# A change to a kernel

A Trainium2 kernel in Tile. Each change is traced through the code before it is run; then its result is given, and at the end why.

## The inputs

From the reference program:

~~~python
D_MODEL = 1024
BATCH = 1
SEQ = 512
DEPTH = 2
GRID_W = 64
NA_HEADS = 8
NA_HEAD_DIM = 64
NA_WIN_ROWS = 8
NA_WIN_COLS = 16
NA_W = NA_HEADS * NA_HEAD_DIM
RET_HEADS = 4
RET_QK_DIM = 128
RET_V_DIM = 256
RET_CHUNK = 128
RET_QK_W = RET_HEADS * RET_QK_DIM
RET_V_W = RET_HEADS * RET_V_DIM
ROPE_BASE = 10000.0
IN_SIZES = (NA_W, NA_W, NA_W, RET_QK_W, RET_QK_W, RET_V_W, RET_V_W, D_MODEL, D_MODEL)
IN_SPLITS = tuple(int(s) for s in np.cumsum(IN_SIZES)[:-1])
D_IN = int(sum(IN_SIZES))
D_FF = 2816
CONV_W = 3
PLE_DIM = 256
LN_EPS = 1e-5
GN_EPS = 1e-6
DEEPNORM_ALPHA = (2.0 * DEPTH) ** 0.25
DEEPNORM_BETA = (8.0 * DEPTH) ** -0.25
kernel_name = "hybrid_na2d_retention_deepnorm_encoder"
_drawn_inputs = setup_inputs
def setup_inputs(seed: int = 0) -> dict:
    key = jax.random.key(seed)
    ks = jax.random.split(key, 20)
    f32 = jnp.float32
    nrm = lambda k, shape: jax.random.normal(k, shape, f32)
    beta = DEEPNORM_BETA
    col_scale = np.ones((D_IN,), np.float32)
    col_scale[2 * NA_W:3 * NA_W] = beta
    v0 = 3 * NA_W + 2 * RET_QK_W
    col_scale[v0:v0 + RET_V_W] = beta
    gam = 1.0 - 2.0 ** (-5.0 - np.arange(RET_HEADS))
    base_logit = jnp.asarray(np.log(gam / (1.0 - gam)), f32)
    return {
        "x": nrm(ks[0], (BATCH, SEQ, D_MODEL)),
        "p": nrm(ks[1], (DEPTH, BATCH, SEQ, PLE_DIM)),
        "w_in": nrm(ks[2], (DEPTH, D_MODEL, D_IN)) * (D_MODEL ** -0.5) * jnp.asarray(col_scale),
        "na_rpb": 0.02 * nrm(ks[3], (DEPTH, NA_HEADS, 2 * NA_WIN_ROWS - 1, 2 * NA_WIN_COLS - 1)),
        "ret_decay_f": base_logit + 0.01 * nrm(ks[4], (DEPTH, RET_HEADS)),
        "ret_decay_b": base_logit + 0.01 * nrm(ks[5], (DEPTH, RET_HEADS)),
        "w_branch_a": nrm(ks[6], (DEPTH, NA_W, D_MODEL)) * (NA_W ** -0.5) * beta,
        "w_branch_b": nrm(ks[7], (DEPTH, RET_V_W, D_MODEL)) * (RET_V_W ** -0.5) * beta,
        "w_out": nrm(ks[8], (DEPTH, D_MODEL, D_MODEL)) * (D_MODEL ** -0.5) * beta,
        "ln1_g": 1.0 + 0.02 * nrm(ks[9], (DEPTH, D_MODEL)),
        "ln1_b": 0.02 * nrm(ks[10], (DEPTH, D_MODEL)),
        "w_up": nrm(ks[11], (DEPTH, D_MODEL, 2 * D_FF)) * (D_MODEL ** -0.5) * beta,
        "conv_w": nrm(ks[12], (DEPTH, CONV_W, 2 * D_FF)) * (CONV_W ** -0.5),
        "conv_b": 0.02 * nrm(ks[13], (DEPTH, 2 * D_FF)),
        "w_down": nrm(ks[14], (DEPTH, D_FF, D_MODEL)) * (D_FF ** -0.5) * beta,
        "w_ple_gate": nrm(ks[15], (DEPTH, D_MODEL, D_MODEL)) * (D_MODEL ** -0.5),
        "w_ple_proj": nrm(ks[16], (DEPTH, PLE_DIM, D_MODEL)) * (PLE_DIM ** -0.5) * beta,
        "ln2_g": 1.0 + 0.02 * nrm(ks[17], (DEPTH, D_MODEL)),
        "ln2_b": 0.02 * nrm(ks[18], (DEPTH, D_MODEL)),
    }
def setup_inputs(seed=0):
    import zlib
    import numpy as np
    out = dict(_drawn_inputs(seed))
    spreads = {}
    factors = {'na_rpb': 54.139,
     'ret_decay_f': 22.664,
     'ret_decay_b': 22.888,
     'w_branch_a': 5.787,
     'conv_b': 8.0}
    for name, (base, spread) in spreads.items():
        noise = np.random.default_rng([zlib.crc32(name.encode()), seed]).standard_normal(out[name].shape)
        drawn = base * np.exp(spread * noise) if base else spread * noise
        out[name] = __import__('jax').numpy.asarray(drawn.astype(out[name].dtype))
    for name, factor in factors.items():
        out[name] = (out[name] * factor).astype(out[name].dtype)
    return out
~~~

## The kernel

This version passes the check below. Parts that the changes do not touch are left out, as marked.

~~~python
import math
import numpy as np
import concourse.bass as bass
import concourse.tile as tile
from concourse import mybir
F32 = mybir.dt.float32
F32R = mybir.dt.float32r
AF = mybir.ActivationFunctionType
ALU = mybir.AluOpType
AX = mybir.AxisListType
P = 128
D = 1024
T = 512
DEPTH = 2
NCH = 148
DFF = 2816
NF = DFF // P
LN_EPS = 1e-5
GN_EPS = 1e-6
ALPHA = (2.0 * DEPTH) ** 0.25
RPB_PAD = 16
RPB_N = 8 * 15 * 31
N_UNIT = 27
N_RAW = 3
N_W = 3
N_TMP = 6
N_WARM = 9
UP0, DN0 = 82, 126
SEGS = (3, 4, 4)
LOOK = 3
HELD = {3: ("a", "c"), 4: ("c",)}
XT_HELD = (("t3",), ("t3", "t4"))
DEEP = 5
FILL = ("q1", "k1", "ga4", "nq0", "nk0", "q2", "ga5", "k2", "ga6", "nq1", "nk1", "q3", "ga7", "k3", "nq2", "nk2",
        "nq3", "nk3", "vn")
RET_AT = (1, 5, 9, 15)
NA_AT = (17, 19, 21, 23, 25, 27, 30, 32)
ORD = ('vector', 'scalar', 'tensor', 'gpsimd', 'sync')
RESIDENT = {(l, c) for l in range(DEPTH) for c in range(68, 72)}
VG0 = ("p0", "p1", "0a", "0c", "1a", "1c", "ga0", "0t1", "ga1", "0t2", "ga2", "0d", "0t3", "1t1", "0t4", "ga3", "1t2", "q0", "1d", "1t3", "k0", "1t4")
VG1 = ("0a", "0c", "1a", "1c", "ga0", "0t1", "ga1", "0t2", "ga2", "0d", "0t3", "1t1", "0t4", "ga3", "1t2", "q0", "1d", "1t3", "k0", "1t4")
VG = (VG0, VG1)
BOUND = ("t4a", "t4b", "p0", "tr", "p1")
VG_DEEP = 3
VG_EARLY = "d"
VG_HELD = (("0t1", "1t1", "0t2", "1t3", "0c"), ("0a", "0c", "0t1", "1t1", "1t3"))
def _ap(t, off, dims):
    return bass.AP(t.tensor, t.offset + off, [list(t.ap[0])] + [list(d) for d in dims])
class _Ordered:
    on = set()
    def __init__(self, tc, eng, name):
        self.tc, self.eng, self.name = tc, eng, name
    def __getattr__(self, op):
        f = getattr(self.eng, op)
        if self.name not in _Ordered.on:
            return f
        def g(*a, **k):
            r = f(*a, **k)
            self.tc.keep_in_program_order(r)
            return r
        return g
class _Engines:
    def __init__(self, tc):
        for n in ("vector", "scalar", "tensor", "gpsimd", "sync"):
            setattr(self, n, _Ordered(tc, getattr(tc.nc, n), n))
def _f(a):
    return a.bitcast(F32)
def trunk(tc, wpack, x_nat, x_tr, p_tr, rpb, decay, ln_par, ln_col, conv, cos_t, sin_t, dist, xi_d, zd, mask, ident_d, out):
    nc = _Engines(tc)
    _Ordered.on = set()
    from contextlib import ExitStack
    with ExitStack() as es:
        pool = lambda name, bufs, **k: es.enter_context(tc.tile_pool(name=name, bufs=bufs, **k))
# ... lines 74 to 81 left out
        pp = pool("psum", 8, space=bass.MemoryType.PSUM)
        dp = pool("scr", 1, space=bass.MemoryType.DRAM)
        cnt = [0]
        def nm(s):
            cnt[0] += 1
            return f"{s}_{cnt[0]}"
        def unit_r(s):
            return up.tile([P, 2, 512], F32R, tag="u", name=nm(s))
        def unit_f(s, shape=(P, 1024)):
            return up.tile(list(shape), F32, tag="u", name=nm(s))
        def tmp(s, n=512):
            return tp.tile([P, n], F32, tag="t", name=nm(s))
        def bank(s):
            return pp.tile([P, 512], F32, tag="b", name=nm(s))
        def small(s, n):
            return sp.tile([P, n], F32, tag=f"s{n}", name=nm(s))
        ident = cp.tile([P, P], F32, name="ident")
        dist_sb = cp.tile([P, 384], F32, name="dist_sb")
        xi_sb = cp.tile([P, 512], F32, name="xi_sb")
        zd_sb = cp.tile([P, 4], F32, name="zd_sb")
        mask_sb = cp.tile([P, 512], F32, name="mask_sb")
        cos_sb = cp.tile([P, 512], F32, name="cos_sb")
        sin_sb = cp.tile([P, 512], F32, name="sin_sb")
        mhalf = cp.tile([P, 8], F32, name="mhalf")
        nc.gpsimd.memset(mhalf, -0.5)
        def split(hi, lo, src):
            nc.scalar.copy(hi, src)
            nc.vector.tensor_sub(lo, src, _f(hi))
        class Item:
            def __init__(self, kind, src, width, pool=None, plus=None, own=None):
                self.kind, self.src, self.width, self.pool, self.plus, self.own = kind, src, width, pool, plus, own
                self.raw = self.hl = None
                self.nxt = self.early = self.block = None
# ... lines 115 to 145 left out
        def vg_items(l):
            by = {}
            for b in range(2):
                pos = {(q, j): (l, 12 * b + 2 * i + j, 0, 1024) for i, q in enumerate("acbd") for j in range(2)}
                for it in block_items(pos, {k[1:]: up for k in VG_HELD[l] if k[0] == str(b)}, VG_EARLY):
                    it.block = b
                    by.setdefault(f"{b}{it.kind}", []).append(it)
            return [it for k in VG[l] for it in (by[k] if k in by else plain_items(l, k))]
# ... lines 154 to 166 left out
        class Stream:
# ... lines 168 to 191 left out
            def add(self, it):
                l, c, o, w = it.plus
                nc.gpsimd.dma_start(it.raw[:, :w], wpack[l, c][:, o:o + w], accum_op=ALU.add)
            def flush(self, block):
                for it in self.late.pop(block):
                    self.add(it)
            def fetch(self, it, part=None):
                l, c, o, w = it.src
                if it.raw is None:
                    if it.own:
                        it.raw = up.tile([P, 1024], F32, tag="u", name=nm("raw" + it.kind))
                    else:
                        it.raw = rp.tile([P, 1024], F32, tag="raw", name=nm("raw"))
                cs = slice(0, w) if part is None else slice(part * 512, (part + 1) * 512)
                nc.sync.dma_start(it.raw[:, cs], wpack[l, c][:, o + cs.start:o + cs.stop])
                if it.plus is not None:
                    self.add(it)
            def load(self, n, part=None):
                while self.nload < min(n, len(self.seq)):
                    it = self.seq[self.nload]
                    if it.src is not None and it.kind != "t3":
                        self.fetch(it, part)
                        if it.early is not None:
                            self.fetch(it.early)
                    self.nload += part != 0
                    if part == 0:
                        return
            def prep(self, n, part=None):
                while self.nprep < min(n, len(self.seq)):
                    if part is None:
                        self.load(self.nprep + 1)
                    it = self.seq[self.nprep]
                    if it.hl is None:
                        if it.pool is xp:
                            if self.xw is None:
                                self.xw = [xp.tile([P, 8, 2, 512], F32R, tag="xt", name=nm("xw")), 0]
                            it.hl = tuple(self.xw[0][:, self.xw[1] + i].rearrange("p a b -> p (a b)") for i in range(2))
                            self.xw[1] += 2
                        else:
                            pl, th, tl = (up, "u", "u") if it.pool is not None else (wp, "hi", "lo")
                            it.hl = (pl.tile([P, 1024], F32R, tag=th, name=nm("hi")), pl.tile([P, 1024], F32R, tag=tl, name=nm("lo")))
                    hi, lo = it.hl
                    cs = slice(0, it.width) if part is None else slice(part * 512, (part + 1) * 512)
                    split(hi[:, cs], lo[:, cs], it.raw[:, cs])
                    if part == 0:
                        return
                    if it.nxt is not None:
                        it.nxt.raw = it.raw
                        if it.nxt.kind == "t1" and it.nxt.block in self.late:
                            self.late[it.nxt.block].append(it.nxt)
                        else:
                            self.add(it.nxt)
                    it.raw = None
                    self.nprep += 1
            def get(self, ahead=None):
                if ahead is None:
                    n, room = self.nget + 1, N_W - (self.seq[self.nget].pool is None)
                    while n < min(len(self.seq), self.nget + 1 + self.deep):
                        it = self.seq[n]
                        if it.pool is None:
# ... lines 252 to 258 left out
                else:
                    self.prep(self.nget + 1 + ahead)
                self.load(self.nprep + LOOK)
                it = self.seq[self.nget]
                w, it.hl = it.hl, None
                self.nget += 1
                return w
        ws = Stream()
        def mm3(ps, lh, ll, rh, rl, start, stop, more=False):
            nc.tensor.matmul(ps, lh, rh, start=start, stop=False, skip_group_check=more)
            nc.tensor.matmul(ps, lh, rl, start=False, stop=False, skip_group_check=more)
            nc.tensor.matmul(ps, ll, rh, start=False, stop=stop, skip_group_check=more)
        def gemm_t(xs, nk=8, wt=None, off=0):
            hi, lo = ws.get() if wt is None else wt
            ps = bank("gt")
            for k in range(nk):
                c = slice(off + k * P, off + (k + 1) * P)
                xh, xl = xs(k)
                mm3(ps, hi[:, c], lo[:, c], xh, xl, k == 0, k == nk - 1)
            return ps
        def gn_part(ps, lh, w, c, t, nchunk):
            hi, lo = w
            for kk in range(2):
                k = 2 * c + kk
                r = slice(kk * 512, (kk + 1) * 512)
                mm3(ps, lh(k, 0, t), lh(k, 1, t), hi[:, r], lo[:, r], k == 0, k == 2 * nchunk - 1)
        def gemm_n(lh, nchunk, pss, upto=None, post=None, ahead=lambda c: None):
            pss += [bank("gn") for _ in range(4)]
            for c in range(nchunk if upto is None else upto):
                w = ws.get(ahead(c))
                for t in range(4):
                    gn_part(pss[t], lh, w, c, t, nchunk)
                    if post is not None and c == nchunk - 1:
                        post(t, pss[t])
                yield
        def gemm_n_tok(lh, nchunk, pss, first):
            w = [ws.get(ahead=nchunk - 1 - c) for c in range(first, nchunk)]
            for t in range(4):
                if t >= len(pss):
                    pss.append(bank("gn"))
                for c in range(first, nchunk):
                    gn_part(pss[t], lh, w[c - first], c, t, nchunk)
                yield t
        def drain(g):
            for _ in g:
                pass
        def rstd_of(var, eps, n):
            v = small("ve", n)
            nc.vector.tensor_scalar_add(v, var, eps)
            r = small("rstd", n)
            nc.gpsimd.tensor_tensor(r, v, mhalf[:, :n], ALU.pow)
            return r
        def to_xt(xt, z, t):
            for h in range(2):
                ps = bank("tr")
                for k in range(4):
                    nc.tensor.transpose(ps[:, k * P:(k + 1) * P], z[:, (4 * h + k) * P:(4 * h + k + 1) * P], ident)
                s3 = ps.rearrange("p (k c) -> p k c", c=P)
                split(xt[:, 4 * h:4 * h + 4, 0, t * P:(t + 1) * P], xt[:, 4 * h:4 * h + 4, 1, t * P:(t + 1) * P], s3)
        def ln_consts(l, which):
            g = unit_f("lng")
            b = unit_f("lnb")
            nc.sync.dma_start(g, ln_par[l, 2 * which:2 * which + 1, :].to_broadcast([P, D]))
            nc.sync.dma_start(b, ln_par[l, 2 * which + 1:2 * which + 2, :].to_broadcast([P, D]))
            return g, b
        def ln_tile(z, st, g, b, parts):
            mv = small("mv", 2)
            nc.vector.bn_aggr(mv, st)
            r = rstd_of(mv[:, 1:2], LN_EPS, 1)
            nc.vector.scalar_tensor_tensor(z, z, mv[:, 0:1], g, op0=ALU.subtract, op1=ALU.mult)
            for i in range(parts):
                c = slice(i * D // parts, (i + 1) * D // parts)
                nc.vector.scalar_tensor_tensor(z[:, c], z[:, c], r, b[:, c], op0=ALU.mult, op1=ALU.add)
        def proj_ln(lh, nchunk, z, add, g, b, done, follow):
            st = [sp.tile([P, 2, 6], F32, tag="bn", name=nm("bn")) for _ in range(4)]
            def half(t, cb, ps):
                zz = z[t][:, cb * 512:(cb + 1) * 512]
                add(zz, ps)
                nc.vector.bn_stats(st[t][:, cb, :], zz)
            n1 = nchunk - 4
            deep = 4 + follow
            drain(gemm_n(lh, nchunk, [], post=lambda t, ps: half(t, 0, ps), ahead=lambda c: max(2, deep - 2 * (nchunk + n1 - 1 - c))))
            pss = []
            drain(gemm_n(lh, nchunk, pss, upto=n1, ahead=lambda c: max(2, deep - 2 * (n1 - 1 - c))))
            for t in gemm_n_tok(lh, nchunk, pss, nchunk - 4):
                half(t, 1, pss[t])
                ln_tile(z[t], st[t], g, b, 2 if t == 3 else 1)
                if t:
                    done(t - 1)
        warm = tp.tile([P, 512], mybir.dt.bfloat16, tag="t", name="warm")
        nc.vector.memset(warm, 0.0)
        wps = bank("warm")
        for _ in range(N_WARM):
            nc.tensor.matmul(wps, warm[:, :P], warm, start=True, stop=True)
        xt = xp.tile([P, 8, 2, 512], F32R, tag="xt", name="xt_0")
        xf = {}
        def x_load(h, q, kp, part=slice(0, 2)):
            if (h, kp) not in xf:
                xf[h, kp] = unit_f("xf", (P, 2, 2, 256))
            nc.sync.dma_start(xf[h, kp][:, part, q, :], x_tr[h, q, kp][:, part, :])
        def x_split(h, q, kp, part=slice(0, 2)):
            ts, k0 = slice(h * 256, (h + 1) * 256), 4 * q + 2 * kp
            r = slice(k0 + part.start, k0 + part.stop)
            split(xt[:, r, 0, ts], xt[:, r, 1, ts], xf[h, kp][:, part, q, :])
        _Ordered.on = set(ORD)
        ws.late = {0: [], 1: []}
        pst = unit_f("pst")
        for i in range(2):
            nc.sync.dma_start(pst[:, i * 512:(i + 1) * 512], p_tr[0][:, i * 512:(i + 1) * 512])
            ws.load(1, part=i)
        ws.load(2)
        ptr = {0: [unit_r("ptr") for _ in range(2)]}
        for q in range(2):
            for kp in range(2):
                x_load(0, q, kp)
                ws.load(3 + 2 * q + kp)
        for i in range(2):
            split(ptr[0][i][:, 0, :], ptr[0][i][:, 1, :], pst[:, i * 512:(i + 1) * 512])
            ws.prep(1, part=i)
        def first_half():
            for q in range(2):
                for kp in range(2):
                    x_split(0, q, kp)
                yield
        def second_half():
            ws.load(10)
            for q in range(2):
                for kp in range(2):
                    x_load(1, q, kp)
            ws.load(11)
            nc.sync.dma_start(dl, decay.to_broadcast([P, NDL]))
            nc.sync.dma_start(zd_sb, zd)
            nc.sync.dma_start(cos_sb, cos_t)
            nc.sync.dma_start(sin_sb, sin_t)
            nc.sync.dma_start(xi_sb, xi_d.to_broadcast([P, 512]))
            nc.sync.dma_start(dist_sb, dist)
            nc.sync.dma_start(ident, ident_d)
            nc.sync.dma_start(mask_sb, mask)
            yield
            for q in range(2):
                for kp in range(2):
                    x_split(1, q, kp)
            yield
            yield from decay_logs()
            yield
        NDL = DEPTH * 8
        lgs = cp.tile([P, NDL], F32, name="lgs")
        dl = cp.tile([P, NDL], F32, name="dl_0")
        nlg = cp.tile([P, NDL], F32, name="nlg")
        zeta = cp.tile([P, DEPTH * 4, 4], F32, name="zeta")
        def decay_logs():
            e, den, s2, acc = (cp.tile([P, NDL], F32, name=f"dl_{i}") for i in range(1, 5))
            nc.vector.tensor_scalar_mul(e, dl, -1.0)
            nc.vector.tensor_tensor(e, e, dl, ALU.min)
            nc.scalar.activation(e, e, AF.Exp)
            yield
            nc.vector.tensor_scalar_add(den, e, 2.0)
            nc.vector.reciprocal(den, den)
            nc.vector.tensor_mul(e, e, den)
            nc.vector.tensor_mul(s2, e, e)
            nc.vector.memset(acc, 1.0 / 21.0)
            for d in range(19, 0, -2):
                nc.vector.tensor_mul(acc, acc, s2)
                nc.vector.tensor_scalar_add(acc, acc, 1.0 / d)
            nc.vector.scalar_tensor_tensor(acc, e, 2.0, acc, op0=ALU.mult, op1=ALU.mult)
            nc.vector.tensor_scalar_min(dl, dl, 0.0)
            nc.vector.tensor_sub(lgs, dl, acc)
            nc.vector.tensor_scalar_mul(nlg, lgs, -1.0)
            for l in range(DEPTH):
                for h in range(4):
                    for d in range(2):
                        i = 8 * l + 4 * d + h
                        nc.vector.tensor_scalar_mul(zeta[:, 4 * l + h, 2 * d:2 * d + 2], zd_sb[:, 2 * d:2 * d + 2], lgs[:, i:i + 1])
            yield
            nc.scalar.activation(zeta, zeta, AF.Exp)
        scr = dp.tile([T, D], F32, name="x_scr")
        rscr = dp.tile([DEPTH, T, D], F32, name="r_scr")
        def ple_in(l):
            pst = unit_f("pst")
            nc.sync.dma_start(pst, p_tr[l])
            ptr[l] = [unit_r("ptr") for _ in range(2)]
            for k in range(2):
                split(ptr[l][k][:, 0, :], ptr[l][k][:, 1, :], pst[:, k * 512:(k + 1) * 512])
        def ple_half(l, cb):
            def keep(t, ps):
                r = tmp("pp")
                nc.scalar.copy(r, ps)
                nc.sync.dma_start(rscr[l][t * P:(t + 1) * P, cb * 512:(cb + 1) * 512], r)
            drain(gemm_n(lambda k, s, t: ptr[l][k][:, s, t * P:(t + 1) * P], 1, [], post=keep))
        gscr = dp.tile([8, P, 512], F32, name="g_scr")
        pending = None
        for l in range(DEPTH):
            xs = lambda k: (xt[:, k, 0, :], xt[:, k, 1, :])
            lhx = lambda k, s, t: xt[:, k, s, t * P:(t + 1) * P]
            Vh, Vl, G, qr, kr, qx, kf, wx = ({} for _ in range(8))
            ybt = {}
            def v_tile(hp, t, src):
                if (hp, t // 2) not in Vh:
                    Vh[hp, t // 2] = unit_r("vh")
                    Vl[hp, t // 2] = unit_r("vl")
                split(Vh[hp, t // 2][:, t % 2, :], Vl[hp, t // 2][:, t % 2, :], src)
            def g_tile(hp, t, ng):
                if (hp, t // 2) not in G:
                    G[hp, t // 2] = unit_f("g", (P, 2, 512))
                nc.scalar.activation(G[hp, t // 2][:, t % 2, :], ng, AF.Silu, scale=-1.0)
            def vg_sums(xf):
                S = {k: (up.tile([P, 4, 256], F32R, tag="u", name=nm("sh")), up.tile([P, 4, 256], F32R, tag="u", name=nm("sl")))
                     for k in ("t1", "t2", "t3", "d")}
                op = dict(op0=ALU.mult, op1=ALU.subtract)
                v = lambda t: t.rearrange("p (k c) -> p k c", k=2)
                f = {}
                def parts(kind):
                    for kp in range(2):
                        r = slice(2 * kp, 2 * kp + 2)
                        nc.scalar.copy(S[kind][0][:, r, :], v(f[kind, kp]))
                    for kp in range(2):
                        r = slice(2 * kp, 2 * kp + 2)
                        nc.vector.tensor_sub(S[kind][1][:, r, :], v(f[kind, kp]), _f(S[kind][0][:, r, :]))
                for kp in range(2):
                    f["t1", kp] = tmp("s1")
                    nc.vector.tensor_sub(v(f["t1", kp]), xf[1, kp][:, :, 1, :], xf[1, kp][:, :, 0, :])
                parts("t1")
                yield S
                for kp in range(2):
                    f["t2", kp] = tmp("s2")
                    nc.vector.scalar_tensor_tensor(v(f["t2", kp]), v(f["t1", kp]), -1.0, xf[0, kp][:, :, 0, :], **op)
                parts("t2")
                yield
                for kp in range(2):
                    f["d", kp] = tmp("s4")
                    nc.vector.scalar_tensor_tensor(v(f["d", kp]), v(f["t2", kp]), -1.0, xf[0, kp][:, :, 1, :], **op)
                parts("d")
                yield
                for kp in range(2):
                    f["t3", kp] = tmp("s3")
                    nc.vector.tensor_sub(v(f["t3", kp]), xf[0, kp][:, :, 0, :], xf[1, kp][:, :, 0, :])
                parts("t3")
                yield
            def vg(steps):
                u, v, keep = {}, {}, {}
                two = lambda name: [bank(name) for _ in range(2)]
                S = None
                def product(kind, ps, first):
                    lh = {"a": lambda k, s, i: xt[:, k, s, i * P:(i + 1) * P],
                          "c": lambda k, s, i: xt[:, 4 + k, s, i * P:(i + 1) * P],
                          "t4": lambda k, s, i: xt[:, 4 + k, s, 256 + i * P:256 + (i + 1) * P]}.get(kind)
                    if lh is None:
                        lh = lambda k, s, i: S[kind][s][:, k, i * P:(i + 1) * P]
                    for j in range(2):
                        hi, lo = ws.get()
                        for i in range(2):
                            for kk in range(2):
                                k, r = 2 * j + kk, slice(kk * 512, (kk + 1) * 512)
                                mm3(ps[i], lh(k, 0, i), lh(k, 1, i), hi[:, r], lo[:, r], first and k == 0, k == 3, not first)
                def copies(ps, name):
                    out = [tmp(name) for _ in range(2)]
                    for i in range(2):
                        nc.scalar.copy(out[i], ps[i])
                    return out
                ws.deep = VG_DEEP
                for key in VG[l]:
                    for g in steps.get(key, ()):
                        r = next(g, None)
                        S = r if isinstance(r, dict) else S
# ... lines 523 to 526 left out
                    if kind == "a":
                        u[hp] = two("u")
                        product(kind, u[hp], True)
                        p1 = keep[hp, "p1"] = copies(u[hp], "p1")
                        if 0 in ws.late:
                            behind = small("behind", 1)
                            nc.gpsimd.tensor_tensor(behind, p1[0][:, :1], p1[0][:, :1], ALU.subtract)
                            ws.flush(0)
                    elif kind == "c":
                        w = two("w")
                        product(kind, w, True)
                        p1 = keep.pop((hp, "p1"))
                        for i, t in enumerate(p1):
                            nc.vector.tensor_add(t, t, w[i])
                        for i, t in enumerate(p1):
                            v_tile(hp, i, t)
                    elif kind == "t1":
                        v[hp] = two("v")
                        product(kind, v[hp], True)
                        if hp == 0:
                            ws.flush(1)
                        p5 = unit_f("p5", (P, 2, 512))
                        keep[hp, "p5"] = [p5[:, i] for i in range(2)]
                        for i in range(2):
                            nc.scalar.copy(p5[:, i], v[hp][i])
                    elif kind == "t2":
                        product(kind, u[hp], False)
                        keep[hp, "u2"] = copies(u[hp], "u2")
                    elif kind == "d":
                        product(kind, v[hp], False)
                        for i, t in enumerate(keep.pop((hp, "u2"))):
                            nc.vector.tensor_add(t, t, v[hp][i])
                            g_tile(hp, i, t)
                    elif kind == "t3":
                        product(kind, u[hp], False)
                        for i, t in enumerate(keep.pop((hp, "p5"))):
                            nc.vector.tensor_add(t, t, u[hp][i])
                            g_tile(hp, 2 + i, t)
                    else:
                        product(kind, u[hp], False)
                        for i in range(2):
                            v_tile(hp, 2 + i, u[hp][i])
            def rotated(t1, ps, sc):
                t2 = tmp("t2")
                if sc is None:
                    nc.vector.tensor_mul(t1, ps, cos_sb)
                    nc.vector.tensor_mul(t2[64:128], ps[0:64], sin_sb[0:64])
                    nc.vector.tensor_mul(t2[0:64], ps[64:128], sin_sb[64:128])
                else:
                    op = dict(op0=ALU.mult, op1=ALU.mult)
                    nc.vector.scalar_tensor_tensor(t1, ps, sc, cos_sb, **op)
                    nc.vector.scalar_tensor_tensor(t2[64:128], ps[0:64], sc, sin_sb[0:64], **op)
                    nc.vector.scalar_tensor_tensor(t2[0:64], ps[64:128], sc, sin_sb[64:128], **op)
                nc.vector.tensor_add(t1, t1, t2)
                u = unit_r("qk")
                split(u[:, 0, :], u[:, 1, :], t1)
                return u
            def decays(h):
                w = unit_f("wx", (P, 2, 512))
                lf, lb = 8 * l + h, 8 * l + 4 + h
                W = w[:, 0, :384]
                nc.vector.tensor_scalar_mul(W, dist_sb, nlg[:, lb:lb + 1])
                nc.vector.scalar_tensor_tensor(W, dist_sb, lgs[:, lf:lf + 1], W, op0=ALU.mult, op1=ALU.min)
                nc.scalar.activation(W, W, AF.Exp)
                nc.scalar.activation(w[:, 1, 0:256], xi_sb[:, 0:256], AF.Exp, scale=lgs[:, lb:lb + 1])
                nc.scalar.activation(w[:, 1, 256:512], xi_sb[:, 256:512], AF.Exp, scale=lgs[:, lf:lf + 1])
                return w
            kfs = {}
            def gate_a(m):
                sg = tmp("sga")
                nc.scalar.activation(sg, gemm_t(xs), AF.Sigmoid)
                nc.sync.dma_start(gscr[m], sg)
            def q_head(h):
                wx[h] = decays(h)
                t1 = tmp("t1")
                qr[h] = rotated(t1, gemm_t(xs), None)
                nc.vector.tensor_mul(t1, t1, wx[h][:, 1, :])
                u = qx[h] = unit_r("qx")
                split(u[:, 0, :], u[:, 1, :], t1)
            def k_head(h):
                if h % 2 == 0:
                    kfs[h // 2] = unit_f("kf", (P, 2, 512))
                kf[h] = kfs[h // 2][:, h % 2, :]
                kr[h] = rotated(kf[h], gemm_t(xs), P ** -0.5)
            def ret_head(h):
                q, k, k1, W = qr.pop(h), kr.pop(h), kf.pop(h), wx.pop(h)[:, 0, :]
                A = []
                for c in range(2):
                    ps = bank("s")
                    n = slice(c * 256, (c + 1) * 256)
                    for i in range(2):
                        m = slice((2 * c + 1 - i) * P, (2 * c + 2 - i) * P)
                        mm3(ps[:, i * 256:(i + 1) * 256], k[:, 0, m], k[:, 1, m], q[:, 0, n], q[:, 1, n], True, True)
                    ta = tmp("ta")
                    nc.vector.tensor_mul(ta.rearrange("p (i n) -> p i n", i=2), ps.rearrange("p (i n) -> p i n", i=2),
                                         _ap(W, 0, [[128, 2], [1, 256]]))
# ... lines 623 to 629 left out
                for j in range(4):
# ... lines 631 to 633 left out
                    nc.vector.scalar_tensor_tensor(kz[:, 1, c], ps[:, c], z, _f(kz[:, 0, c]), op0=ALU.mult, op1=ALU.subtract)
                yield
                hc = slice((h % 2) * 256, (h % 2 + 1) * 256)
                vh, vl, gg = (lambda j, x=x: x[h // 2, j // 2][:, j % 2, hc] for x in (Vh, Vl, G))
# ... lines 638 to 644 left out
                split(su[:, 0, :], su[:, 1, :], ps)
                yield
                yb = unit_f("yb", (P, 4, 256))
                qq = qx.pop(h)
                for tq in range(2):
# ... lines 650 to 660 left out
                    st = sp.tile([P, 2, 6], F32, tag="bn", name=nm("gn"))
                    mv = sp.tile([P, 2, 2], F32, tag="gmv", name=nm("gmv"))
# ... lines 663 to 666 left out
                    for i in range(2):
# ... lines 668 to 670 left out
                        nc.vector.tensor_scalar_mul(y, y, r[:, i:i + 1])
                yield
                for dv in range(2):
                    ps = bank("ybt")
# ... lines 675 to 678 left out
                    ybt[2 * h + dv] = u
                yield
            qn, kn, kl, vn = {}, {}, {}, {}
            HALVES = ((slice(0, 64), slice(64, 128)), (slice(64, 128), slice(0, 64)))
            xc = {}
            def column_tiles(k):
                for kk in (k, k + 1):
                    xc[kk] = unit_r("xc")
                    for i in range(2):
                        nc.scalar.copy(xc[kk][:, i, :].rearrange("p (t r c) -> p r t c", t=4, c=16),
                                       xt[:, kk, i, :].rearrange("p (r t c) -> p r t c", t=4, c=16))
            def na_q(m):
                ps = gemm_t(xs)
                qs = tmp("qs")
                nc.scalar.activation(_ap(qs, 0, [[16, 8], [128, 3], [1, 16]]), _ap(ps, 8, [[64, 8], [16, 3], [1, 16]]),
                                     AF.Copy, scale=0.125)
                nc.scalar.activation(_ap(qs, 384, [[16, 8], [8, 2], [1, 8]]), _ap(ps, 0, [[64, 8], [56, 2], [1, 8]]),
                                     AF.Copy, scale=0.125)
                u = qn[m] = unit_r("qn")
                for i, (a, b) in enumerate(HALVES):
                    nc.scalar.copy(u[a, i, :], qs[a])
                    nc.vector.tensor_sub(u[b, i, :], qs[a], _f(u[a, i, :]))
            def na_k(m):
                ps = gemm_t(xs)
                u = kn[m] = unit_r("kn")
                w = kl[m] = unit_r("kl")
                for i, (a, b) in enumerate(HALVES):
                    nc.scalar.copy(u[a, i, :], ps[a])
                    nc.scalar.copy(u[b, i, :], ps[a])
                    nc.vector.tensor_sub(w[a, i, :], ps[a], _f(u[a, i, :]))
                    nc.vector.tensor_sub(w[b, i, :], ps[a], _f(u[a, i, :]))
            def na_v():
                def lhc(k, s, t):
                    if k % 2 == 0 and k < 6 and k + 2 not in xc:
                        column_tiles(k + 2)
                    return xc[k][:, s, t * P:(t + 1) * P]
                def vn_tile(t, ps):
                    u = vn[t] = up.tile([P, 8, 2, 64], F32R, tag="u", name=nm("vn"))
                    split(u[:, :, 0, :], u[:, :, 1, :], ps.rearrange("p (h f) -> p h f", f=64))
                yield from gemm_n(lhc, 4, [], post=vn_tile)
            ya, yat = {}, {}
            def na_head(h):
                m, rr = h // 2, (h % 2) * 64
                tb = bp.tile([P, 249], F32, tag="tb", name=nm("tb"))
                nc.sync.dma_start(tb, rpb[l, h])
                B = bp.tile([P, 512], F32, tag="B", name=nm("B"))
                for o, off, st in ((0, 0, 16), (256, 8, 0)):
                    v3 = lambda x: x[:, o:o + 256].rearrange("p (b r j) -> p b r j", b=2, j=16)
                    nc.vector.tensor_add(v3(B), _ap(tb, off, [[st, 2], [31, 8], [1, 16]]), v3(mask_sb))
                S = unit_f("S")
                q, k, kw = qn[m], kn[m], kl[m]
                hs = slice(rr, rr + 64)
                def kv(a, g):
                    return _ap(a, 16 * g if g < 3 else 0, [[16 if g < 3 else 48, 2], [64, 8], [1, 16]])
# ... lines 733 to 754 left out
                for g in range(4):
                    nc.vector.tensor_scalar_mul(S[:, g * 256:(g + 1) * 256], S[:, g * 256:(g + 1) * 256], rc[:, g:g + 1])
                yield
                order = [(0, 0), (3, 0), (0, 1), (1, 0), (1, 1), (2, 0), (2, 1), (3, 1)]
                pt = []
                for b in range(2):
                    ps = bank("pt")
                    for i in range(4):
                        g, bb = order[4 * b + i]
                        nc.tensor.transpose(ps[:, i * P:(i + 1) * P], S[:, g * 256 + bb * P:g * 256 + (bb + 1) * P], ident)
                    u = unit_r("pt")
                    split(u[:, 0, :], u[:, 1, :], ps)
                    pt.append(u)
                yield
                po = bank("na")
                ov = {0: _ap(po, 0, [[384, 2], [1, P]]), 1: po[:, 0:256], 2: po[:, 128:384], 3: po[:, 256:512]}
                for i, kt in enumerate((1, 3, 2, 0)):
                    c = slice((kt % 2) * 256, (kt % 2) * 256 + 256)
                    lv = vn[kt][:, h, :, :].rearrange("p s f -> p (s f)")
                    for sp_ in range(2):
                        nc.tensor.matmul(ov[kt], lv, pt[kt // 2][:, sp_, c], start=i == 0 and sp_ == 0, stop=i == 3 and sp_ == 1)
                if h % 2 == 0:
                    ya[m] = tmp("ya")
                yl = tmp("yl")
                nc.scalar.copy(yl[0:64], po[64:128])
                nc.vector.tensor_add(ya[m][hs], po[0:64], yl[0:64])
                if h % 2:
                    u = yat[m] = unit_r("yat")
                    for o, dims, so, sdims in ((8, [[64, 8], [16, 3], [1, 16]], 0, [[16, 8], [128, 3], [1, 16]]),
                                               (0, [[64, 8], [56, 2], [1, 8]], 384, [[16, 8], [8, 2], [1, 8]])):
                        split(_ap(u[:, 0, :], o, dims), _ap(u[:, 1, :], o, dims), _ap(ya[m], so, sdims))
                yield
            sab = {}
            def gates():
                for m in range(8):
                    sab[m] = unit_f("sab", (P, 2, 512))
                    nc.scalar.activation(sab[m][:, 1, :], gemm_t(xs), AF.Sigmoid)
                    yield
                    bb = gemm_t(lambda k: (ybt[k][:, 0, :], ybt[k][:, 1, :]))
                    nc.vector.tensor_mul(sab[m][:, 1, :], bb, sab[m][:, 1, :])
                    yield
            fill = {"q": q_head, "k": k_head, "nq": na_q, "nk": na_k, "ga": gate_a, "p": lambda cb: ple_half(l, cb)}
            sums = vg_sums(xf)
            if l == 0:
                rest, head = second_half(), first_half()
                vg({"p1": [head], "0a": [head], "0c": [rest], "1c": [sums, rest], "0t1": [sums], "ga1": [sums], "ga2": [sums, rest], "0d": [rest], "0t3": [rest]})
            else:
                ws.late = {1: []}
                rest = pending(2, xt, xf)
                vg({"1a": [rest], "1c": [sums, rest], "0t1": [sums], "ga1": [sums], "ga2": [sums]})
            _Ordered.on = set()
            ws.deep = DEEP
            plan = {}
            def at(slot, g):
                plan.setdefault(slot, []).append(g)
            for h, s0 in enumerate(RET_AT):
                g = ret_head(h)
                for i in (0, 2, 3, 5):
                    at(s0 + i, g)
            for h in range(8):
                g = na_head(h)
                for i, s0 in enumerate((20, 22, 25)):
                    at(s0 - 20 + NA_AT[h], g)
            def fillers():
                for i, f in enumerate(FILL):
                    if f == "vn":
                        yield from na_v()
                        continue
                    if FILL[i + 1:i + 2] == ("vn",):
                        column_tiles(0)
                    fill[f[:-1]](int(f[-1]))
                    yield
                yield from gates()
            fl = fillers()
            slot = 0
            while True:
                for g in plan.pop(slot, []):
                    next(g)
                slot += 1
                if next(fl, 0) == 0:
                    break
            assert not plan, plan
            xsrc = x_nat if l == 0 else scr
            xn = []
            for t in range(4):
                z = unit_f("xn")
                nc.sync.dma_start(z, xsrc[t * P:(t + 1) * P, :])
                xn.append(z)
            mt = []
            for m in range(8):
                if m % 2 == 0:
                    wa = ws.get()
                ba = gemm_t(lambda k: (yat[k][:, 0, :], yat[k][:, 1, :]), nk=4, wt=wa, off=(m % 2) * 512)
                sa, sb = sab[m][:, 0, :], sab[m][:, 1, :]
                if m % 4 == 0:
                    for i in range(m, m + 4):
                        nc.sync.dma_start(sab[i][:, 0, :], gscr[i])
                nc.vector.tensor_mul(sa, ba, sa)
                nc.vector.tensor_add(sa, sa, sb)
# ... lines 854 to 862 left out
            xt = xp.tile([P, 8, 2, 512], F32R, tag="xt", name=nm("x1t"))
            def add_res(zz, ps):
                nc.vector.scalar_tensor_tensor(zz, zz, ALPHA, ps, op0=ALU.mult, op1=ALU.add)
            done1 = lambda t: to_xt(xt, xn[t], t)
            proj_ln(lambda k, s, t: mt[k][:, s, t * P:(t + 1) * P], 4, xn, add_res, g1, b1, done1, 3)
            R = [unit_f("R") for _ in range(4)]
            for t in range(4):
                nc.sync.dma_start(R[t], rscr[l][t * P:(t + 1) * P, :])
            for cb in range(2):
                c = slice(cb * 512, (cb + 1) * 512)
                def ple_tile(t, ps):
                    sg = tmp("psg")
                    nc.scalar.activation(sg, ps, AF.Sigmoid)
                    nc.vector.tensor_mul(R[t][:, c], R[t][:, c], sg)
                    nc.vector.scalar_tensor_tensor(R[t][:, c], xn[t][:, c], ALPHA, R[t][:, c], op0=ALU.mult, op1=ALU.add)
                if cb:
                    drain(gemm_n(lhx, 4, [], post=ple_tile))
                    continue
                pss = [bank("gn") for _ in range(4)]
                w = [ws.get(), ws.get()]
                for i in range(2):
                    for t in range(3):
# ... lines 885 to 888 left out
                for i in range(2, 4):
                    w = ws.get()
                    for t in range(4):
                        gn_part(pss[t], lhx, w, i, t, 4)
                        if i == 3:
                            ple_tile(t, pss[t])
            cw = bp.tile([P, 2 * NF, 4], F32, tag="cw", name=nm("cw"))
            nc.sync.dma_start(cw, conv[l])
            last = l == DEPTH - 1
            _Ordered.on = set(ORD)
            def up_tile(i):
                half = []
                for ab in range(2):
                    ps = gemm_t(xs)
                    ci = ab * NF + i
                    a = tmp("ca")
                    nc.scalar.activation(a, ps, AF.Identity, bias=cw[:, ci, 3:4], scale=cw[:, ci, 1:2])
                    nc.vector.scalar_tensor_tensor(a[:, 1:], ps[:, :-1], cw[:, ci, 0:1], a[:, 1:], op0=ALU.mult, op1=ALU.add)
# ... lines 907 to 914 left out
            st = [sp.tile([P, 2, 6], F32, tag="bn", name=nm("bn")) for _ in range(4)]
            for s, n in enumerate(SEGS):
                a11, k2, sa, sb, sums = {}, {}, {}, {}, []
                def s_parts(p, g1, g2):
                    ta, tb = tmp("ta"), tmp("tb")
                    op = dict(op0=ALU.mult, op1=ALU.subtract)
                    nc.vector.tensor_sub(ta[:, H1], g2[:, H2], g1[:, H2])
                    nc.vector.scalar_tensor_tensor(tb[:, H1], ta[:, H1], -1.0, g1[:, H1], **op)
                    nc.vector.tensor_sub(tb[:, H2], g1[:, H1], g1[:, H2])
                    nc.vector.scalar_tensor_tensor(ta[:, H2], tb[:, H1], -1.0, g2[:, H1], **op)
                    sa[p], sb[p] = unit_r("sa"), unit_r("sb")
                    split(sa[p][:, 0, :], sa[p][:, 1, :], ta)
                    split(sb[p][:, 0, :], sb[p][:, 1, :], tb)
                for p in range(n):
                    g1 = up_tile(tile)
                    if p % 2 == 0:
                        a11p = up.tile([P, 2, 2, 256], F32R, tag="u", name=nm("a11"))
# ... lines 932 to 936 left out
                    split(k2[p][:, 0, :], k2[p][:, 1, :], g2)
                    sums.append((p, g1, g2))
                    if p < n - 1:
                        s_parts(*sums.pop())
                fin = s == len(SEGS) - 1
                lhs = {
                    "a": lambda p, h, i: a11[p][:, h, i * P:(i + 1) * P],
                    "c": lambda p, h, i: k2[p][:, h, i * P:(i + 1) * P],
                    "t1": lambda p, h, i: sa[p][:, h, i * P:(i + 1) * P],
                    "d": lambda p, h, i: sa[p][:, h, 256 + i * P:256 + (i + 1) * P],
                    "t2": lambda p, h, i: sb[p][:, h, i * P:(i + 1) * P],
                    "t3": lambda p, h, i: sb[p][:, h, 256 + i * P:256 + (i + 1) * P],
                    "t4": lambda p, h, i: k2[p][:, h, 256 + i * P:256 + (i + 1) * P],
                }
                def product(kind, ps, first):
                    drain(products(kind, ps, first))
                def products(kind, ps, first):
                    lh = lhs[kind]
                    w = []
                    if kind == "t4":
                        w = [ws.get(), ws.get()]
                        order = [(j, kk, i) for i in range(2) for j in range(2) for kk in range(2)]
                    else:
                        order = [(j, kk, i) for j in range(2) for i in range(2) for kk in range(2)]
                    for o, (j, kk, i) in enumerate(order):
                        if kind == "t4" and o == 4:
                            yield
                        p = 2 * j + kk
                        if p >= n:
                            continue
                        if j == len(w):
                            w.append(ws.get())
                        hi, lo = w[j]
                        r = slice(kk * 512, (kk + 1) * 512)
                        mm3(ps[i], lh(p, 0, i), lh(p, 1, i), hi[:, r], lo[:, r], first and p == 0, p == n - 1, not first)
                    yield
                def into(t, c, ps, op=ALU.add):
                    nc.vector.tensor_tensor(R[t][:, c], R[t][:, c], ps, op)
                def stats(t, cb):
                    if fin:
                        nc.vector.bn_stats(st[t][:, cb, :], R[t][:, (N1, N2)[cb]])
                if fin and last:
                    g2c, b2c = ln_consts(l, 1)
                if fin and not last:
                    gb = cp.tile([P, 2, 8], F32, name="gb")
                    nc.sync.dma_start(gb, ln_col[l])
                mv, rs, nmr = {}, {}, {}
                def moments(t):
                    mv[t] = small("mv", 2)
                    nc.vector.bn_aggr(mv[t], st[t])
                    rs[t] = rstd_of(mv[t][:, 1:2], LN_EPS, 1)
                def norm(t, R=R):
                    nc.vector.tensor_scalar(R[t], R[t], mv[t][:, 0:1], rs[t], op0=ALU.subtract, op1=ALU.mult)
                def norm_gb(t, R=R):
                    nmr = small("nmr", 1)
                    nc.vector.scalar_tensor_tensor(nmr, mv[t][:, 0:1], -1.0, rs[t], op0=ALU.mult, op1=ALU.mult)
                    nc.scalar.activation(R[t], R[t], AF.Identity, bias=nmr, scale=rs[t])
                    nc.gpsimd.tensor_tensor(R[t], R[t], g2c, ALU.mult)
                    if t == 0:
                        norm_gb_end(t)
                def norm_gb_end(t, R=R):
                    eng = nc.gpsimd if t == 0 else nc.vector
                    eng.tensor_tensor(R[t], R[t], b2c, ALU.add)
                    nc.sync.dma_start(out[t * P:(t + 1) * P, :], R[t])
                def norm_g(t, R=R):
                    nc.vector.scalar_tensor_tensor(R[t], R[t], mv[t][:, 0:1], g2c, op0=ALU.subtract, op1=ALU.mult)
                def norm_b(t, R=R):
                    for c in (N1, N2):
                        nc.vector.scalar_tensor_tensor(R[t][:, c], R[t][:, c], rs[t], b2c[:, c], op0=ALU.mult, op1=ALU.add)
                        nc.sync.dma_start(out[t * P:(t + 1) * P, c], R[t][:, c])
                def out_pair(t, xt, xf, R=R):
                    h = t // 2
                    for k in range(4):
                        if k % 2 == 0:
                            xf[h, k // 2] = unit_f("xf", (P, 2, 2, 256))
                        ps = bank("tr")
                        f = xf[h, k // 2][:, k % 2]
# ... lines 1014 to 1016 left out
                        for q in range(2):
                            kk = k + 4 * q
                            nc.scalar.activation(f[:, q, :], ps[:, q * 256:(q + 1) * 256], AF.Identity, bias=gb[:, 1, kk:kk + 1], scale=gb[:, 0, kk:kk + 1])
                    yield
                    for k in range(4):
                        ts = slice(t * P, (t + 2) * P)
                        split(xt[:, k:k + 5:4, 0, ts], xt[:, k:k + 5:4, 1, ts], xf[h, k // 2][:, k % 2])
                    yield
                two = lambda name: [bank(name) for _ in range(2)]
                u, v = two("u"), two("v")
# ... lines 1027 to 1068 left out
                for k in BOUND if not last else ("t4a", "t4b"):
                    if k[0] == "p":
                        ple_half(l + 1, int(k[1]))
                    elif k == "tr":
                        ws.xw = None
                        xt = xp.tile([P, 8, 2, 512], F32R, tag="xt", name=nm("xt"))
# ... lines 1075 to 1091 left out
def _stat(w):
    K, N = w.shape
    return w.reshape(K // P, P, N // P, P).transpose(2, 1, 0, 3).reshape(N // P, P, K)
def _mov(w):
    K, N = w.shape
    return w.reshape(K // 256, 2, P, N // 512, 512).transpose(3, 0, 2, 1, 4).reshape(N // 512, K // 256, P, 1024)
def _blocks(w):
    q = w.reshape(NF // 2, 2, P, 2, 512)
    piece = lambda k, p0, p1: q[p0:p1, "ab".find(k) < 0 and 1 or 0, :, int(k in "bd")].transpose(1, 0, 2).reshape(P, -1)
    ch, p0 = [], 0
    for n in SEGS:
        if n == 4:
            ch += [piece(k, p0 + 2 * j, p0 + 2 * j + 2) for k in "acbd" for j in range(2)]
        else:
            ch += [piece(k, p0, p0 + 2) for k in "acbd"]
            ch += [np.concatenate([piece(k, p0 + 2, p0 + 3) for k in kk], axis=1) for kk in ("ac", "bd")]
        p0 += n
    return ch
# ... lines 1110 to 1136 left out
def _rpb_windows(rpb):
    flat = np.pad(rpb.reshape(DEPTH, RPB_N), ((0, 0), (RPB_PAD, RPB_PAD)))
    h = np.arange(8)[:, None, None, None] * 465
    rq = np.arange(8)[None, :, None, None]
    u = np.arange(16)[None, None, :, None]
    idx = RPB_PAD + h + (7 - rq) * 31 + 7 - u + np.arange(249)
    return flat[:, idx.reshape(8, P, 249)]
def _consts():
# ... lines 1145 to 1159 left out
    mk = lambda v: np.tile(np.where(v, 0.0, -1e30).astype(f).reshape(P, 2, 1, 16), (1, 1, 8, 1)).reshape(P, 256)
    mask = np.concatenate([mk(vi), mk(ve)], 1)
    return cos_t, sin_t, dist, xi, zd, mask, np.eye(P, dtype=f)
def kernel(x, p, w_in, na_rpb, ret_decay_f, ret_decay_b, w_branch_a, w_branch_b, w_out,
# ... lines 1164 to 1166 left out
    A = lambda v: np.asarray(v)
# ... lines 1168 to 1188 left out
    args = [nc.dram_tensor(f"in_{k}", v.shape, F32, kind="ExternalInput").ap() for k, v in arr.items()]
    o = nc.dram_tensor("out_0", (T, D), F32, kind="ExternalOutput").ap()
# ... lines 1191 to 1195 left out
~~~

## The check

Each version is built for the chip and then run in the instruction-level simulator with its race detector on. The run must end, and the outputs must be finite and agree with the reference within bounds. A version can fail by a data race, a semaphore race, a deadlock, NaN or inf, wrong values, a read of memory that it has not written, or a refusal by the build. The simulator fills memory that was never written with NaN and refuses most reads of bytes that still belong to an earlier tile. Tile gives a tile its slot at its first write; tiles of one tag take their slots in the order in which the code first writes them, while other ready work may be reordered; a deadlock over slots is found when the kernel is built.

## Change 1, to the kernel above

~~~diff
--- before.py
+++ after.py
@@ -371,7 +371,10 @@
         for q in range(2):
             for kp in range(2):
                 x_load(0, q, kp)
-                ws.load(3 + 2 * q + kp)
+                ws.load(min(5, 3 + 2 * q + kp))
+        for q in range(2):
+            for kp in range(2):
+                x_load(1, q, kp)
         for i in range(2):
             split(ptr[0][i][:, 0, :], ptr[0][i][:, 1, :], pst[:, i * 512:(i + 1) * 512])
             ws.prep(1, part=i)
@@ -382,9 +385,6 @@
                 yield
         def second_half():
             ws.load(10)
-            for q in range(2):
-                for kp in range(2):
-                    x_load(1, q, kp)
             ws.load(11)
             nc.sync.dma_start(dl, decay.to_broadcast([P, NDL]))
             nc.sync.dma_start(zd_sb, zd)
@@ -440,11 +440,16 @@
             for k in range(2):
                 split(ptr[l][k][:, 0, :], ptr[l][k][:, 1, :], pst[:, k * 512:(k + 1) * 512])
         def ple_half(l, cb):
+            if cb == 0:
+                pk[:] = [unit_f("pp") for _ in range(4)]
             def keep(t, ps):
-                r = tmp("pp")
-                nc.scalar.copy(r, ps)
-                nc.sync.dma_start(rscr[l][t * P:(t + 1) * P, cb * 512:(cb + 1) * 512], r)
+                nc.scalar.copy(pk[t][:, cb * 512:(cb + 1) * 512], ps)
             drain(gemm_n(lambda k, s, t: ptr[l][k][:, s, t * P:(t + 1) * P], 1, [], post=keep))
+        pk = []
+        def ple_keep(l):
+            for t in range(4):
+                nc.sync.dma_start(rscr[l][t * P:(t + 1) * P, :], pk[t])
+            yield
         gscr = dp.tile([8, P, 512], F32, name="g_scr")
         pending = None
         for l in range(DEPTH):
@@ -797,11 +802,11 @@
             sums = vg_sums(xf)
             if l == 0:
                 rest, head = second_half(), first_half()
-                vg({"p1": [head], "0a": [head], "0c": [rest], "1c": [sums, rest], "0t1": [sums], "ga1": [sums], "ga2": [sums, rest], "0d": [rest], "0t3": [rest]})
+                vg({"p1": [head], "0a": [head], "1a": [ple_keep(l)], "0c": [rest], "1c": [sums, rest], "0t1": [sums], "ga1": [sums], "ga2": [sums, rest], "0d": [rest], "0t3": [rest]})
             else:
                 ws.late = {1: []}
                 rest = pending(2, xt, xf)
-                vg({"1a": [rest], "1c": [sums, rest], "0t1": [sums], "ga1": [sums], "ga2": [sums]})
+                vg({"0c": [ple_keep(l)], "1a": [rest], "1c": [sums, rest], "0t1": [sums], "ga1": [sums], "ga2": [sums]})
             _Ordered.on = set()
             ws.deep = DEEP
             plan = {}
~~~

### Trace

1. The hunks in order.
 - Preamble: `ws.load` is capped at 5, and four `x_load(1, q, kp)` calls are added. They touch tags `u` and `raw` and the sync queue.
 - `second_half`: the same four loads are removed.
 - `ple_half`: two 512-column `tmp("pp")` copies per token tile become halves of four `unit_f("pp")` tiles. This touches tags `t` and `u` and the scalar engine.
 - `ple_keep`: a new generator with four full-row DMAs into `rscr[l]`.
 - Layer 0 steps gain `"1a": [ple_keep(l)]`. Layer 1 steps gain `"0c": [ple_keep(l)]`.

2. The cap. `3 + 2 * q + kp` gives 3, 4, 5, 6, so the calls become 3, 4, 5, 5. Item 5 is now not requested in the preamble. Who requests it? The list VG0 begins p0, p1, 0a, 0a, 0c, 0c, so item 5 is the second 0c chunk. The first `ws.get` ends with `self.load(self.nprep + LOOK)`. `ws.prep(1, part=i)` has made `nprep` 1, so at least load(4) follows. As preparation moves on, `prep` itself calls `self.load(self.nprep + 1)` before using `it.raw`. No item can be split without a raw tile, so the omission only delays the transfer.

3. Can the partial loads break? `load(1, part=0)` and `load(1, part=1)` are untouched, and `self.nload += part != 0` still counts item 0 once. The later `ws.load(10)` and `ws.load(11)` are loops on `nload` and do not depend on a starting value.

4. The moved x loads. `x_load(1, q, kp)` creates `xf[1, kp]` at q = 0 and fills q = 1 in the same tile. The readers are `x_split(1, q, kp)` after `second_half`'s first yield, and `vg_sums`, which reads `xf[1, kp]` from "1c" on. Both come after the preamble in the code. No other writer of `xf[1, kp]` exists in layer 0 before them. The keys, slices and shapes are the same as before. The first `next(rest)` at "0c" still reaches its constants and its yield.

5. Names in `ple_half`. `pk = []` is bound after the function definition but before the layer loop, and the first call comes from `vg`. `pk[:] = ...` is a slice assignment on a free variable, so it does not make a local name. `keep` reads `pk[t]` when `post` runs. cb = 0 replaces the list and cb = 1 fills the other columns of the same four tiles. In layer 0 the order is p0, p1. At the boundary it is `"p0", "tr", "p1"`. Both halves are written before any `ple_keep`.

6. Which layer does each `ple_keep` write? In layer 0, p0 and p1 fill `pk` with layer 0 data, and step "1a" is reached after 0a and 0c, so `rscr[0]` gets it. At the boundary `ple_half(l + 1, ...)` replaces `pk` with layer 1 data. That is long after the "1a" step emitted the DMAs on the old tiles. In layer 1 `ple_keep(l)` binds l = 1 and writes `rscr[1]`. The readers `nc.sync.dma_start(R[t], rscr[l][...])` come after `proj_ln` in each layer, later in code and through the tracked `dp` tile. "0c" is in VG1 and "1a" is in VG0, so both generators run. `next(g, None)` returns None, so `S` keeps its value.

7. Operand legality. `nc.scalar.copy(pk[t][:, c], ps)` reads PSUM and writes SBUF as F32 [128, 512], which ScalarE may do. The DMA moves SBUF [128, 1024] F32 to a DRAM row block of 1024 with no cast, so the sync queue can issue it. SBUF to DRAM avoids PSUM, which DMA cannot reach. The total for tag `u` is fixed at 27 slots and the new tile has the 4 KiB size of the others.

8. Slots of `u` in layer 0, while `_Ordered.on = set(ORD)` holds each engine in program order. Can a first write before `ple_keep` need a slot that only `ple_keep` frees? First writes up to step "1a", with nothing released:
 - pst 1, xf 4, ptr 2, pp 4, raws of 0a carried into 0t1 2.
 - 0c held as hi and lo for two chunks 4, raws of 1a 2.
 - `Vh` and `Vl` of `v_tile` 2.
 That makes 21. Which raws are `own` is set in `block_items`, which is left out; two more for the 0c raws would give 23. Both stay below 27 even without any release, and pst and ptr do end earlier. The first two `vg_sums` kinds start at "1c", after `ple_keep`, and so does the held 0t1. No wait can lead back to the "1a" DMAs.

9. After "1a" in layer 0. Once the four DMAs finish, the live set is what it was before the change, since xf[1] was already allocated at "0c". For their data the DMAs wait only for scalar copies of p0 and p1. Those wait on the matmuls of p0 and p1, whose operands are prepared earlier. The sync instructions in front are the loads of `ws.load(11)` and the constants. The loads need `raw` slots: items 8, 9 and 10 if 1a is own, three against `N_RAW = 3`, released by splits already emitted. The removed x loads stood between load(10) and load(11), and nothing waited on them in that place.

10. Slots at the boundary, the tighter place. The `pp` tiles live from p0 to "0c" of layer 1. Tiles that may still be live by then:
 - R 4, since `pending(2, xt, xf)` uses R[2] and R[3] at "1a"; R[0] and R[1] are probably free by then.
 - xf for h = 0 2, ptr 2, pp 4.
 - 0a held 4, 0c held 4, raws of 0a 2, raws of 1a 2.
 The sum is 24, or 26 with own 0c raws. `N_UNIT` is 27. The xf pair for h = 1 is created by `pending`, which runs at "1a", after `ple_keep` at "0c". The product of 0a makes only `tmp` copies, and `v_tile` runs after the step of "0c".

11. Does the last segment add to that? Its `k2` units are read by t4a and t4b, both before "p0" in BOUND, so their slots free without help from any later instruction. The a11, sa and sb units are used in earlier products. A `pp` copy may wait on those matmuls, but TensorE reached them earlier in its own order, so this is a delay. The lines in `down_items` and lines 1027 to 1068 are left out, so the exact set held there is not seen.

12. How far does preparation run ahead of "0c" in layer 1? With `ws.deep` 3, the second get of 0a looks at items up to 1a.0, whose hi and lo come from `wp`. If `DEEP` = 5 applies at p1, it also ends at 1a.0. The held 0t1 is not reached before "0c", so its four units do not enter step 10's sum.

13. Tag `t` in both places: `ple_half` no longer takes any of the six `tmp` slots, so the pressure there only falls. PSUM banks still come from `bank("gn")`. Each bank's copy remains its only reader, so bank reuse is unchanged.

14. Ordering of memory. The `pp` tile has two scalar writes and one DMA read, all on a pool tile that Tile follows. The next user of a slot waits for the DMA's completion count, which the Trainium skill (DMA: Bandwidth & Descriptors) gives as the point where the transfer is finished. Values are the same fp32 copies, merely stored in one row transfer.

15. Weighing. No fault was met in names, coverage, layer index or operands. The riskiest new access is the long-lived `unit_f("pp")` at the boundary. It is closed by `"0c": [ple_keep(l)]` coming before `pending` at "1a", with about 24 to 26 of 27 slots taken. The remaining doubt is a slot cycle through unseen lines. The forecast is that the version passes.

Verdict before the run: it passes the check (chance of passing: 82 in 100).

### Result

The version passed the check.

## Why change 1 passed

A near version deadlocked:

~~~text
DeadlockException: Deadlock detected!
Tile raw_12_128 (needed by I-129, InstDMACopy from kernel.py::58) is waiting for a slot of tag 'raw' of pool 'raw' (bufs=3); all of that tag's slots are held by raw_11_125, raw_3_108, raw_4_112.
Tile tb_454_2648 (needed by I-2649, InstDMACopy from kernel.py::728) is waiting for a slot of tag 'tb' of pool 'bias' (bufs=2); all of that tag's slots are held by tb_388_2310, tb_428_2512.
If the tiles on a line above must be live at the same time, raise bufs= for their tag or give some of them another tag.
  line 1196, in kernel: with tile.TileContext(nc) as tc:
~~~

From that version to this one:

~~~diff
--- before.py
+++ after.py
@@ -372,5 +372,5 @@
             for kp in range(2):
                 x_load(0, q, kp)
-                ws.load(3 + 2 * q + kp)
+                ws.load(min(5, 3 + 2 * q + kp))
         for q in range(2):
             for kp in range(2):
~~~

The place most easily broken is the preamble, where `x_load(1, q, kp)` now stands before the `ptr` splits. The rule is the check's: tiles of one tag are first written in code order. The two new `xf` tiles therefore take their `u` slots before the two `ptr` tiles, and `_Ordered.on = set(ORD)` keeps each engine in program order.

In the near version, `ws.load(3 + 2 * q + kp)` reaches 6. Items 0, 1, 4 and 5 (p0, p1 and both 0c chunks) then all want a `raw` slot, and `N_RAW` is 3. The message shows this: `raw_12_128` waits while `raw_3_108`, `raw_4_112` and `raw_11_125` hold the slots. By the naming order, `raw_3` is p0's.

The code gives the likely cycle. The x loads stand behind raw_12's DMA on sync. The `ptr` splits wait for those loads by tag order. The p0 split that releases `raw_3` stands behind the `ptr` splits on scalar and vector. The message names the slots, not this whole circle; its `tb` line is likely only a later wait.

`ws.load(min(5, 3 + 2 * q + kp))` stops at three `raw` tiles, so the x loads go out without waiting for `raw_3`. The original could load item 5 because its `x_load(1, q, kp)` calls came later, in `second_half`.

On a chip. No chip run of this version is shown, and a pass in the simulator leaves that open.

The trace in hindsight. Step 2 examined the deciding line and misread it. "so the omission only delays the transfer" is false: the cap keeps a fourth `raw` tile off three slots and prevents the deadlock. Step 4 checked readers and keys of the moved loads, but not their new place before the `ptr` splits in tag `u`. Step 8 counted 21 `u` tiles, which recounts correctly, but weighed a cycle through `ple_keep` only. Its remark that two `vg_sums` kinds start at "1c" is also wrong: that step advances `sums` once and writes only t1, and t2 starts at "0t1". Step 15's riskiest place, the boundary, is not the one the near run exposes.

The 24 in step 10 also adds up, on unseen lines and a guess about R. The pass settles that no slot cycle exists there. The message settles that the 0c raw of layer 0 is not own: `raw_11_125` is in pool `raw`, so the 23 variant falls away. The 26 variant concerns layer 1 and falls away only if `block_items`, which is left out, treats 0c the same way there.

To carry over. When loads move ahead of splits in a program-ordered stretch, count the tiles of every tag that the queue in front of them needs. Then check whether the split that frees a slot stands behind a first write that tag order holds back until those loads.
